# A change to a kernel

A Trainium2 kernel in raw Bass. Each change is traced through the code before it is run; then its result is given, and at the end why.

## The inputs

From the reference program:

~~~python
D_MODEL = 1024
BATCH = 1
SEQ = 256
DEPTH = 1
CHUNK = 64
EPS = 1e-6
A_HEADS = 16
A_HEAD_DIM = 64
A_WIDTH = A_HEADS * A_HEAD_DIM
LEFT_CHUNKS = 8
BAND = (LEFT_CHUNKS + 1) * CHUNK
REL_CLIP = 128
SSM_INNER = 2 * D_MODEL
SSM_HEAD_DIM = 64
SSM_HEADS = SSM_INNER // SSM_HEAD_DIM
SSM_GROUPS = 4
SSM_HPG = SSM_HEADS // SSM_GROUPS
SSM_STATE = 128
CONV_WIDTH = 4
CONV_CH = SSM_INNER + 2 * SSM_GROUPS * SSM_STATE
DT_MIN = 0.001
DT_MAX = 0.1
MEM_LEN = 256
X_HEADS = 4
X_HEAD_DIM = 256
X_WIDTH = X_HEADS * X_HEAD_DIM
N_BRANCH = 3
IN_SPLITS = (
    A_WIDTH,
    2 * A_WIDTH,
    3 * A_WIDTH,
    3 * A_WIDTH + SSM_INNER,
    3 * A_WIDTH + SSM_INNER + CONV_CH,
    3 * A_WIDTH + SSM_INNER + CONV_CH + SSM_HEADS,
    3 * A_WIDTH + SSM_INNER + CONV_CH + SSM_HEADS + X_WIDTH,
)
IN_COLS = 3 * A_WIDTH + SSM_INNER + CONV_CH + SSM_HEADS + X_WIDTH + N_BRANCH * D_MODEL
N_EXPERTS = 32
TOP_K = 4
D_EXPERT = D_MODEL
SWIGLU_LIMIT = 7.0
SWIGLU_ALPHA = 1.702
~~~

The reference program's inputs, by name, type and shape:

~~~text
x: float32 [1, 256, 1024]
mem: float32 [1, 256, 1024]
norm_mix: float32 [1, 1024]
w_in: float32 [1, 1024, 12320]
a_q_gain: float32 [1, 64]
a_k_gain: float32 [1, 64]
a_rel_bias: float32 [1, 16, 257]
conv_w: float32 [1, 4, 3072]
conv_b: float32 [1, 3072]
dt_bias: float32 [1, 32]
a_log: float32 [1, 32]
d_skip: float32 [1, 32]
ssm_norm: float32 [1, 2048]
norm_mem: float32 [1, 1024]
w_mem_kv: float32 [1, 1024, 2048]
x_q_gain: float32 [1, 256]
x_k_gain: float32 [1, 256]
w_br_a: float32 [1, 1024, 1024]
w_br_b: float32 [1, 2048, 1024]
w_br_c: float32 [1, 1024, 1024]
w_out: float32 [1, 1024, 1024]
norm_ffn: float32 [1, 1024]
w_router: float32 [1, 1024, 32]
b_router: float32 [1, 32]
w_gate: float32 [1, 32, 1024, 1024]
b_gate: float32 [1, 32, 1024]
w_up: float32 [1, 32, 1024, 1024]
b_up: float32 [1, 32, 1024]
w_down: float32 [1, 32, 1024, 1024]
b_down: float32 [1, 32, 1024]
~~~

## The kernel

This version passes the check below. Parts that the changes do not touch are left out, as marked.

~~~python
from contextlib import ExitStack
import concourse.bass as bass
from concourse import mybir
P = 128
F32 = mybir.dt.float32
F32R = mybir.dt.float32r
BF16 = mybir.dt.bfloat16
I32 = mybir.dt.int32
U32 = mybir.dt.uint32
ALU = mybir.AluOpType
ACT = mybir.ActivationFunctionType
AX = mybir.AxisListType.X
EPS = 1e-6
D = 1024
T = 256
TT = T // P
KC = D // P
NB = 512
A_HEADS, A_DIM = 16, 64
X_HEADS, X_DIM = 4, 256
MEM = 256
CHUNK = 64
REL_CLIP = 128
INNER = 2048
GROUPS, STATE, SSM_HEADS, SSM_DIM = 4, 128, 32, 64
GW = INNER // GROUPS
CONV_CH = INNER + 2 * GROUPS * STATE
CONV_T = CONV_CH // P
TAPS = 4
EXPERTS, TOP_K = 32, 4
BLK = 64
PASSES = T // BLK
LIMIT, ALPHA = 7.0, 1.702
MASKED = -1e30
LEAST = -87.0
RSQRT_SEED = 1597463007.0
SKEW = T + P
# ... lines 38 to 42 left out
BLOCKS = ([("xbc", 0), ("xbc", 1), ("q", 0), ("xbc", 2), ("xbc", 3), ("q", 1), ("xbc", 4), ("xbc", 5)]
# ... lines 44 to 49 left out
BLOCK_AT = {b: n for n, b in enumerate(BLOCKS)}
QUARTERS = 4
UNITS = QUARTERS * len(BLOCKS)
HALVES = 3
SPLITS = 4
GATES = ("gb", "ga", "gc")
def block_groups():
    out = []
    for name, i in BLOCKS:
        if name == "bb":
            if i % 2 == 1:
                out += [(name, i // 2, h) for h in range(2)]
        else:
            out += [(name, i, h) for h in range(2)]
    return out
GEMM = block_groups()
GEMM_AT = {g: n for n, g in enumerate(GEMM)}
def first(name, i=0):
    return QUARTERS * BLOCK_AT[(name, i)]
def block_end(name, i):
    return first(name, 2 * i + 1 if name == "bb" else i) + QUARTERS
def schedule():
    extra = [[] for _ in range(UNITS + 2)]
    def at(w, *step):
        extra[w].append(step)
# ... lines 75 to 129 left out
    def norm_of_heads(name, squares, sums, root, scale=()):
        for t in range(TT):
            at(squares[t], "square", name, t)
            at(sums[t], "headsum", name, t)
        at(root, "headnorm", name)
        for t, w in enumerate(scale):
            at(w, "headscale", name, t)
# ... lines 137 to 182 left out
N_UNITS = GROUPS * TT
POOL_UNITS = [w for w in range(QUARTERS - 1, UNITS, QUARTERS)
              if not first("z", 0) <= w < block_end("v", 1) and w < first("ba", 0)]
SCHED = schedule()
MISC_GROUPS = {"memT": 1, "hT": 1, "headT": 2, "scores2": 2, "probsT2": 2, "values2": 1, "scores": 1, "probsT": 1, "values": 1, "xsT": 1, "dtT": 1, "dt": 1, "cs": 1, "cb": 1,
               "yT": 2, "mergedT": 2, "outT": 2}
def misc_index():
    at, n = {}, 0
    for step in SCHED:
        at[step] = n
        n += MISC_GROUPS.get(step[0], 0)
        if step[0] == "ssm":
            n += 1 + step[3]
    at["tail"] = n
    at["places"] = n + TT + 1
    at["end"] = n + 2 * TT + 1
    return at
MISC_AT = misc_index()
def values_end(m):
    return MISC_AT[("values", m, m - A_HEADS)] + 1
def ssm_end(u):
    return MISC_AT[("ssm", u, u // TT, u % TT)] + 1 + u % TT
def hybrid_block_kernel(nc, x, mem, g_mix, w_in, w_dt, a_gains, rel_rev, conv_w, conv_b, dt_bias, a_log, d_skip,
                        g_ssm, g_mem, w_mem_kv, x_gains, w_br_a, w_br_b, w_br_c, w_out, norm_ffn, w_router,
                        b_router, w_gate, b_gate, w_up, b_up, w_down, b_down, bias_dram, out):
    with ExitStack() as ctx:
        def sb(name, shape, dt=F32):
            return ctx.enter_context(nc.sbuf_tensor(name, shape, dt))
        sems = {}
        def sem(name):
            if name not in sems:
                sems[name] = ctx.enter_context(nc.semaphore(name))
            return sems[name]
        REGION = 2048
        N_REGIONS = 14
        PART = 2 * NB
        WEIGHTS_END = N_REGIONS * REGION + HALVES * REGION + SPLITS * 2 * PART
        LOWER = 3 * D // 2
        ARENA = WEIGHTS_END + LOWER + P - SSM_HEADS
        base = (nc.sbuf_base + 31) // 32 * 32
        sb("arena", [P, ARENA + 8])
        def placed(name, shape, dt, offset):
            return nc.alloc_sbuf_tensor_at(name, shape, dt, offset=base + 4 * offset)
        S = placed("regions", [P, N_REGIONS + 7, REGION], F32, 0)
        SR = placed("regions_r", [P, N_REGIONS, REGION], F32R, 0)
        halves = placed("halves", [P, HALVES, 4, NB], F32, N_REGIONS * REGION)
        splits = placed("splits", [P, SPLITS, 2, 2, NB], F32R, (N_REGIONS + HALVES) * REGION)
        def by_token(i):
            return S[:, i].rearrange("p (t d) -> p t d", t=TT)
        def by_channel(i):
            return S[:, i].rearrange("p (c t) -> p c t", c=KC)
        def split_pair(hi, lo):
            return [SR[:, r].rearrange("p (c t) -> p c t", c=KC) for r in (hi, lo)]
# ... lines 236 to 268 left out
        after = sb("after", [P, P])
# ... lines 270 to 275 left out
        gmem_sb = sb("gmem_sb", [P, KC])
        gssm_sb = sb("gssm_sb", [P, INNER // P])
        gain2_sb = sb("gain2_sb", [P, KC])
        gain2_rows = sb("gain2_rows", [P, KC])
        ag_sb = sb("ag_sb", [P, 2])
        xg_sb = sb("xg_sb", [P, 4])
        cw_sb = sb("cw_sb", [P, CONV_T, TAPS])
        cb_sb = sb("cb_sb", [P, CONV_T])
        head_rows = sb("head_rows", [P, 4, SSM_HEADS])
        wdt_sb = S[:, 10, 0:KC * SSM_HEADS].rearrange("p (c h) -> p c h", c=KC)
        wr_sb = sb("wr_sb", [P, KC, EXPERTS])
        craw = sb("craw", [P, 2, 2, T + TAPS])
        work = sb("work", [P, 4, NB])
        tmp = sb("tmp", [P, 2, NB])
        cbm = sb("cbm", [P, 2, 384])
        cs_hi, a_rows = tmp[:, 0, 0:T].bitcast(F32R), tmp[:, 0, T:2 * T].rearrange("p (t s r h) -> p t s r h", t=TT, s=2, r=4)
        shade = S[:, 8, 2 * NB:3 * NB].rearrange("p (k l) -> p k l", k=4)
        flat = craw[:].rearrange("p a b t -> p (a b t)")
        cuts = [tmp[:, 1, 0:T], tmp[:, 1, T:2 * T], flat[:, 0:T], flat[:, T:2 * T]]
        spread_l = SR[:, 3].rearrange("p (s t u i) -> p s t u i", s=2, t=TT, u=4)
        spread_r = SR[:, 10].rearrange("p (s t h l) -> p s t h l", s=2, t=TT, h=4)
        stat = sb("stat", [P, 256])
        ss_x, rs_x = stat[:, 0:2], stat[:, 4:6]
        ss_h = stat[:, 8:40]
        mx, rc = stat[:, 40:42], stat[:, 42:44]
# ... lines 301 to 334 left out
        TURNED = {"yT": (ybT, gssm_sb), "memT": (memT, gmem_sb), "hT": (hT, gain1_sb)}
        NORMS = {"q": (q_raw, A_HEADS, rs_q, 0), "k": (k_raw, A_HEADS, ss_h, 1), "kx": (kx_raw, X_HEADS, ss_h, 2),
# ... lines 337 to 340 left out
        yb, xgT = sig[:, 0], sig[:, 1].rearrange("p (c j) -> p c j", c=KC)
        spare = craw[:].rearrange("p a b t -> p (a b t)")
        tables = cbm[:].rearrange("p a n -> p (a n)")
        squares = spare[:, 0:D]
        bias_raw = spare[:, 0:3 * NB // 2]
        bias_cuts = [v.bitcast(BF16) for v in (tables[:, 0:384], dtw[:].rearrange("p a n -> p (a n)"), tables[:, 384:768])]
        pick = sb("pick", [P, BLK], BF16)
        hot = spare[:, 64:64 + TT * BLK].rearrange("p (t j) -> p t j", t=TT)
        hot_w = spare[:, 192:192 + TT * 2 * BLK].rearrange("p (t r j) -> p t r j", t=TT, r=2)
        hot_wT = spare[:, 448:448 + T].rearrange("p (t j) -> p t j", t=TT)
        NPAD = PASSES * EXPERTS + 1
        place4 = tables[:, 0:TT * NPAD].rearrange("p (t i) -> p t i", t=TT)
        weight4 = tables[:, 260:260 + TT * PASSES * EXPERTS].rearrange("p (t i) -> p t i", t=TT)
        picks = tables[:, 520:520 + PASSES * EXPERTS]
        matches = work[:, 2, 0:TT * TOP_K * EXPERTS].rearrange("p (t k e) -> p t k e", t=TT, k=TOP_K)
        matched = work[:, 3, 0:TT * TOP_K * EXPERTS].rearrange("p (t k e) -> p t k e", t=TT, k=TOP_K)
        ps = ctx.enter_context(nc.psum_tensor("ps", [P, 8, NB], F32))
        GEMM_BANKS, EXP_BANK, MISC_BANKS = (0, 1, 2, 3), 7, (4, 5, 6)
        ACC, D_BANK = (0, 1, 2, 3), 7
        X_BANK = MISC_BANKS[MISC_AT["places"] % 3]
        G_BANK, U_BANK = (bank for bank in MISC_BANKS if bank != X_BANK)
        gemm_taken = sem("gemm_taken")
        gain2_landed = sem("gain2_landed")
        misc_ready, misc_taken = sem("misc_ready"), sem("misc_taken")
        exp_ready, exp_taken = sem("exp_ready"), sem("exp_taken")
        landed = [sem(f"half_landed{k}") for k in range(HALVES)]
        bias_landed = [sem(f"bias_landed{k}") for k in range(4)]
        hi_ready, lo_ready, lo_ready_pool = sem("rounded"), sem("rest_by_vector"), sem("rest_by_pool")
        unit_used = sem("quarter_used")
        SLOTS, LOADS = 5, 3
        MATRICES = EXPERTS * LOADS
        ROUND, ROUNDS = 5, 5
        AHEAD, TURNS = 4, ROUND * LOADS // SLOTS
        LATE = MATRICES - 3 * LOADS
        FIRST_PIECES, SECOND_PIECES = (3, 3, 4, 4, 4), (4, 2, 2, 2, 2)
        e_landed = [sem(f"expert_landed{k}") for k in range(SLOTS)]
        e_done = [sem("gate_done"), sem("up_done"), sem("down_done")]
        HALVES_OF = ((0, 4), (4, 8))
        LAST_PIECES = [HALVES_OF] * 6 + [((0, 4), (4, 6), (6, 8)), ((0, 2), (2, 4), (4, 6), (6, 7), (7, 8)),
                                         ((0, 4), (4, 6), (6, 8))]
        piece_landed = [[sem(f"last_landed{k}{n}") for n in range(len(LAST_PIECES[k]))] for k in range(3 * LOADS)]
        again_landed = [sem(f"again_landed{k}") for k in range(LOADS)]
        def landings(slot, turn):
            return 16 * (FIRST_PIECES[slot] + (turn > 0) * SECOND_PIECES[slot] + 2 * (turn > 1) + max(turn - 2, 0))
        MISC_END = MISC_AT["end"]
        COUNT_BANK = EXP_BANK
        GEMM_END = len(GEMM)
        def pool_rests(n):
            return sum(w < n for w in POOL_UNITS)
        def quarter(w):
            m = w // 2
            return halves[:, m % HALVES, 2 * (w % 2):2 * (w % 2) + 2], splits[:, w % SPLITS, 0], splits[:, w % SPLITS, 1]
        def weight_src(name, i):
            def rows(w, c0):
                return w.rearrange("(c p) n -> p c n", p=P)[:, :, c0:c0 + NB]
            if name in ("mk", "mv"):
                return rows(w_mem_kv, (0 if name == "mk" else D) + i * NB)
            if name in ("bc", "ba", "wo"):
                return rows({"bc": w_br_c, "ba": w_br_a, "wo": w_out}[name], i * NB)
            if name == "bb":
                return w_br_b[(i % 2) * D:(i % 2 + 1) * D].rearrange("(c p) n -> p c n", p=P)[
                    :, :, (i // 2) * NB:(i // 2 + 1) * NB]
            c0 = {"q": Q0, "k": K0, "v": V0, "z": Z0, "xbc": XBC0, "qx": QX0,
                  "ga": GATE0, "gb": GATE0 + D, "gc": GATE0 + 2 * D}[name]
            return rows(w_in, c0 + i * NB)
        def interleaved(v):
            return v.rearrange("q (p c) -> q c p", c=4)
        def expert_src(k, e):
            return (w_gate, w_up, w_down)[k][e].rearrange("(p c) n -> p c n", p=P)
        def hidden_of(v, h):
            return v.rearrange("p (m g q) -> p g m q", g=2, q=4)[:, h]
        def bias_of(h):
            return bass.AP(tensor=bias_dram.tensor, offset=h * SKEW, ap=[[1, P], [1, T]])
        def backwards(v):
            (lanes, rows), (step, n) = v.ap
            return bass.AP(tensor=v.tensor, offset=v.offset + step * (n - 1), ap=[[lanes, rows], [-step, n]])
        block = ctx.enter_context(nc.Block())
        @block.sync
        def _(sp):
            def load(m):
                name, i = BLOCKS[m // 2]
                if m >= HALVES:
                    done = 2 * (m - HALVES) + 2
                    sp.wait_ge(lo_ready, done - pool_rests(done))
                    if pool_rests(done):
                        sp.wait_ge(lo_ready_pool, pool_rests(done))
                sp.dma_start(halves[:, m % HALVES], weight_src(name, i)[:, 4 * (m % 2):4 * (m % 2) + 4])\
                    .then_inc(landed[m % HALVES], 16)
            def matrix_load(m, c0=0, c1=KC, signal=None):
                slot, chunks = m % SLOTS, slice(c0, c1)
                sp.dma_start(eslots[slot][:, chunks], expert_src(m % LOADS, m // LOADS)[:, chunks])\
                    .then_inc(signal or e_landed[slot], 16)
            def bias_loads():
                for n, rows in enumerate((b_gate, b_up, b_down)):
                    sp.dma_start(bias_raw[:, 256 * n:256 * (n + 1)], rows.rearrange("e (q c) -> (e q) c", q=4))\
                        .then_inc(sem("bias_landed_raw"), 16)
            def place_bias():
                sp.wait_ge(sem("bias_split"), 5)
                for r in range(3):
                    for q in range(4):
                        sp.dma_start(bias_parts[EXPERTS * r:EXPERTS * (r + 1), :, 256 * q:256 * (q + 1)],
                                     bias_cuts[r][q:P:4].rearrange("e (n c) -> e n c", n=3)).then_inc(sem("bias_placed"), 16)
            sp.dma_start(x_in[:, 0], x[0, 0:P]).then_inc(sem("x_landed0"), 16)
            sp.dma_start(gain1_rows, g_mix.rearrange("(c p) -> c p", p=P)).then_inc(sem("gain_landed"), 16)
            for m in range(2 * len(BLOCKS)):
# ... lines 446 to 453 left out
                if m == 2 * BLOCK_AT[("bb", 1)]:
                    sp.wait_ge(misc_ready, MISC_AT[("yT", 3)] + 2)
                    sp.dma_start(mem_sb, mem.rearrange("a (t p) d -> p (a t) d", p=P)).then_inc(sem("mem_landed"), 16)
                if m == 2 * BLOCK_AT[("gc", 0)]:
                    sp.wait_ge(sem("head_sums"), 4 * TT)
                    bias_loads()
                if m == 2 * BLOCK_AT[("gc", 1)]:
                    sp.wait_ge(misc_ready, values_end(A_HEADS + X_HEADS - 1))
                    matrix_load(0, 0, 2)
                    matrix_load(4, 6, 8)
                if m == 2 * BLOCK_AT[("bc", 1)]:
                    sp.wait_ge(unit_used, first("ba", 1) + 4)
                    matrix_load(1, 2, 6)
                if m == 2 * BLOCK_AT[("wo", 0)]:
# ... lines 468 to 471 left out
                if m == 2 * BLOCK_AT[("ba", 1)]:
                    sp.wait_ge(unit_used, first("mv", 1) + 4)
                    matrix_load(2, 0, 2)
                    matrix_load(1, 6, 8)
                if m == 2 * BLOCK_AT[("ba", 1)] + 1:
                    sp.wait_ge(misc_ready, MISC_AT[("headT", "qx", 1)] + 2)
                    matrix_load(0, 2, 6)
            sp.wait_ge(unit_used, first("bc", 1) + 4)
            matrix_load(0, 6, 8)
            matrix_load(1, 0, 2)
            for done, c0 in ((UNITS - 4, 4), (UNITS - 2, 6), (UNITS, 2)):
                sp.wait_ge(lo_ready, done - pool_rests(done))
                sp.wait_ge(lo_ready_pool, pool_rests(done))
                matrix_load(2, c0, c0 + 2)
            for q in range(QUARTERS):
                sp.wait_ge(unit_used, UNITS - 3 + q)
                matrix_load(3, 2 * q, 2 * q + 2)
            matrix_load(4, 0, 2)
            sp.wait_ge(sem("logits_ready"), TT)
            matrix_load(4, 2, 4)
            sp.wait_ge(sem("h2_ready"), 2 * TT)
            sp.wait_ge(sem("x_opened"), 2 * TT)
            matrix_load(4, 4, 6)
            for n in range(3):
                sp.wait_ge(sem("quarter_done"), n + 1)
                matrix_load(SLOTS, 2 * n, 2 * n + 2)
            sp.wait_ge(e_done[0], 1)
            matrix_load(SLOTS, 6, 8)
            for m in range(SLOTS + 1, 3 * SLOTS):
                freed = m - SLOTS
# ... lines 502 to 505 left out
            def round_loads(j, n0, n1):
                for n in range(n0, n1):
                    m, freed = 3 * SLOTS + n, 2 * SLOTS + n
                    sp.wait_ge(e_done[freed % LOADS], j * ROUND + freed // LOADS + 1)
                    sp.dma_start(eslots[m % SLOTS], expert_src(m % LOADS, j * ROUND + m // LOADS))\
                        .then_inc(e_landed[m % SLOTS], 16)
# ... lines 512 to 521 left out
            with sp.If(n_pass > 1):
                with sp.Fori(1, n_pass) as b:
                    with sp.Fori(0, EXPERTS) as e:
                        for k in range(LOADS):
                            sp.wait_ge(sem("down_done"), b * EXPERTS + e)
                            sp.dma_start(eslots[k], expert_src(k, e)).then_inc(again_landed[k], 16)
            for t in range(TT):
                sp.wait_ge(sem("y_ready"), t + 1)
                sp.dma_start(out[0, t * P:(t + 1) * P, 0:NB], y_out[:, 2 * t]).then_inc(sem("y_stored"), 16)
            sp.wait_ge(sem("y_stored"), 16 * 2 * TT)
        @block.gpsimd
        def _(pool):
# ... lines 534 to 566 left out
            for step in SCHED:
                kind = step[0]
                if kind == "rest" and step[1] in POOL_UNITS:
                    w = step[1]
                    raw, hi, lo = quarter(w)
                    pool.wait_ge(hi_ready, w + 1)
                    pool.tensor_tensor(lo, raw, hi.bitcast(F32), ALU.subtract).then_inc(lo_ready_pool, 1)
            pool.wait_ge(sem("bias_split"), 5)
            pool.memset(hot_wT, 0.0).then_inc(sem("hot_wT_zero"), 1)
        @block.scalar
        def _(act):
            roots = [0]
            def root(width):
                roots[0] += 1
                act.wait_ge(sem("variance"), roots[0])
                act.activation(root_out[:, 0:width], root_in[:, 0:width], ACT.Sqrt).then_inc(sem("root_ready"), 1)
            def exp_group(i):
                act.wait_ge(exp_ready, i + 1)
            def load_bias(h):
                act.dma_start(bias4[:, h % 4], bias_of(h)).then_inc(bias_landed[h % 4], 16)
# ... lines 587 to 593 left out
                    .then_inc(sem("row_squares"), 1)
            root(TT)
            n = 0
            br = 0
            n_gates = 0
            for step in SCHED:
                kind = step[0]
                if kind == "split":
                    w = step[1]
                    raw, hi, lo = quarter(w)
                    if w % 2 == 0:
                        act.wait_ge(landed[w // 2 % HALVES], 16 * (w // 2 // HALVES + 1))
                    if w >= SPLITS:
                        act.wait_ge(unit_used, w - SPLITS + 1)
                    act.activation(hi, raw, ACT.Copy).then_inc(hi_ready, 1)
                elif kind in TURNED:
                    pair, gain = TURNED[kind]
                    if step[1] == 0 and kind == "hT":
                        act.wait_ge(sem("gain_ready"), 1)
                    elif step[1] == 0:
                        act.wait_ge(sem("small_landed"), 16 * 12)
                    for k in range(MISC_GROUPS[kind]):
                        n_misc = MISC_AT[step] + k
                        act.wait_ge(misc_ready, n_misc + 1)
                        for j in range(2):
                            c = 2 * (MISC_GROUPS[kind] * step[1] + k) + j
                            act.activation(pair[0][:, c], ps[:, MISC_BANKS[n_misc % 3], j * T:(j + 1) * T], ACT.Copy,
                                           scale=gain[:, c:c + 1]).then_inc(sem(kind + "_rounded"), 1)
                elif kind == "mergedT":
                    for k in range(MISC_GROUPS[kind]):
                        n_misc = MISC_AT[step] + k
                        c2 = MISC_GROUPS[kind] * step[1] + k
                        act.wait_ge(misc_ready, n_misc + 1)
                        act.activation(mergedT[0][:, 2 * c2:2 * c2 + 2],
                                       ps[:, MISC_BANKS[n_misc % 3], :].rearrange("p (c t) -> p c t", c=2), ACT.Copy)\
# ... lines 629 to 637 left out
                elif kind == "take" and step[1:] != ("bc", 1):
# ... lines 639 to 647 left out
                    for h in range(2):
                        act.wait_ge(unit_used, block_end(name, i))
                        src = ps[:, GEMM_BANKS[n % 4], :]
                        func = ACT.Copy
                        if name in ("q", "k", "v", "qx", "mk", "mv"):
                            dst = {"q": q_raw, "k": k_raw, "v": v_sb, "qx": qx_raw, "mk": kx_raw, "mv": vx}[name][:, h, cols]
                            if h == 0 and name == "mv" and i == 0:
                                act.wait_ge(misc_ready, MISC_AT[("scores2", A_HEADS // 2 - 1)] + 2)
                        elif name == "xbc":
                            j = 2 * i + h
# ... lines 658 to 731 left out
                elif kind == "silu":
                    j = step[1]
                    act.wait_ge(sem("conv_done"), j + 1)
                    if 2 * j < INNER // P:
                        if j >= 2:
                            act.wait_ge(misc_ready, MISC_AT[("xsT", j - 2)] + 1)
                        dst = conv_out[:, j % 2]
                    else:
# ... lines 740 to 748 left out
                elif kind == "xsT":
                    j = step[1]
                    act.wait_ge(misc_ready, MISC_AT[step] + 1)
                    act.activation(S[:, 4:6, j * 256:(j + 1) * 256],
                                   ps[:, MISC_BANKS[MISC_AT[step] % 3], :].rearrange("p (t n) -> p t n", t=TT), ACT.Copy)\
# ... lines 754 to 758 left out
                elif kind == "spread":
                    u, d = step[1], step[4]
                    exp_group(1 + 2 * u + d)
                    if u >= 2:
                        act.wait_ge(misc_ready, ssm_end(u - 2))
                    act.activation(work[:, 2 * (u % 2) + d], ps[:, EXP_BANK, :], ACT.Exp).then_inc(exp_taken, 1)
                elif kind == "ysquare":
                    u, g, t = step[1:]
# ... lines 767 to 771 left out
            for t in range(TT):
# ... lines 773 to 780 left out
                act.wait_ge(sem("second_norm"), t + 1)
                act.wait_ge(unit_used, UNITS - 2 + 2 * t)
                for h in range(2):
                    cols = slice(h * NB, (h + 1) * NB)
                    act.activation(h2[:, t].rearrange("q (c p) -> q c p", c=KC)[:, :, 64 * h:64 * h + 64],
                                   x_sb[:, t, cols].rearrange("q (p c) -> q c p", c=KC), ACT.Copy, scale=rs_2[:, t:t + 1]).then_inc(sem("h2_ready"), 1)
            act.wait_ge(sem("top_shifted"), 1)
            act.activation(e4, e4, ACT.Exp).then_inc(sem("top_exp"), 1)
            act.wait_ge(sem("passes_known"), 1)
            n_pass = act.value_load(npass_i[0:1, 0:1], min_val=1, max_val=PASSES)
            def take_places(i, bank):
                act.wait_ge(sem("hot_wT_ready"), i + 1)
                act.activation(hot_wT, ps[:, bank, 0:T].rearrange("p (t j) -> p t j", t=TT),
                               ACT.Copy).then_inc(sem("scatter_ready"), 1)
            def expert(i, ahead=True, closing=False):
                act.wait_ge(sem("g_ready"), i + 1)
                act.activation(sg_sb, g_sb, ACT.Sigmoid, scale=ALPHA).then_inc(sem("sg_ready"), 1)
                if not closing:
                    take_places(i, D_BANK)
                if ahead:
                    act.wait_ge(sem("rows_gathered"), i + 2)
                    act.wait_ge(sem("gu_ready"), i + 1)
                    act.activation(rows_sb, ps[:, X_BANK, :], ACT.Copy).then_inc(sem("rows_copied"), 1)
                act.wait_ge(sem("actT_out"), i + 1)
                act.activation(actT.rearrange("p c j -> p (c j)"), ps[:, G_BANK, :], ACT.Copy)\
                    .then_inc(sem("actT_ready"), 1)
                if closing:
                    take_places(i, X_BANK)
            with act.Fori(0, EXPERTS - 1) as e:
                expert(e)
            expert(EXPERTS - 1, ahead=False, closing=True)
            with act.If(n_pass > 1):
                with act.Fori(1, n_pass) as b:
                    with act.Fori(0, EXPERTS) as e:
                        expert(b * EXPERTS + e, ahead=False)
            for t in range(TT):
                act.wait_ge(sem("sums_ready"), 2 * t + 2)
                act.activation(y_out[:, 2 * t + 1], ps[:, ACC[2 * t + 1], :], ACT.Copy).then_inc(sem("y_copied"), 1)
                act.wait_ge(sem("y_copied"), t + 1)
                act.dma_start(out[0, t * P:(t + 1) * P, NB:2 * NB], y_out[:, 2 * t + 1]).then_inc(sem("y_stored"), 16)
        @block.vector
        def _(dve):
            chain = [0]
            def link(ins):
                chain[0] += 1
                ins.then_inc(sem("vector_chain"), 1)
                dve.wait_ge(sem("vector_chain"), chain[0])
            misc = [0]
            roots = [0]
            def group():
                misc[0] += 1
                dve.wait_ge(misc_ready, misc[0])
                return MISC_BANKS[(misc[0] - 1) % 3]
            def variance(dst, src, width):
                roots[0] += 1
                dve.tensor_scalar(root_in[:, 0:dst.shape[1]], src, 1.0 / width, EPS, ALU.mult, ALU.add)\
                    .then_inc(sem("variance"), 1)
            def inverse_root(dst):
                n = dst.shape[1]
                v, r = root_in[:, 0:n], root_out[:, 0:n]
                dve.wait_ge(sem("root_ready"), roots[0])
                link(dve.reciprocal(dst, r))
                link(dve.tensor_tensor(r, dst, v, ALU.mult))
                link(dve.tensor_tensor(r, r, dst, ALU.mult))
                link(dve.tensor_scalar(r, r, -0.5, 1.5, ALU.mult, ALU.add))
                return dve.tensor_tensor(dst, dst, r, ALU.mult)
            def rstd(dst, src, width):
                variance(dst, src, width)
                link(inverse_root(dst))
            def rstd_here(dst, src, width):
                n = dst.shape[1]
                v, r = root_in[:, 0:n], root_out[:, 0:n]
# ... lines 853 to 1271 left out
            def add_out(t):
                n = GEMM_AT[("wo", 1, t)]
                dve.wait_ge(sem("wo_first_tile"), 1)
                dve.tensor_tensor(x_sb[:, t, NB:2 * NB], x_sb[:, t, NB:2 * NB], ps[:, GEMM_BANKS[n % 4], :], ALU.add)\
                    .then_inc(gemm_taken, 1)
            def add_half(t, part):
                n = GEMM_AT[("wo", 1, t)]
                cols = slice(NB + part * T, NB + (part + 1) * T)
                dve.wait_ge(unit_used, UNITS)
                dve.tensor_tensor(x_sb[:, t, cols], x_sb[:, t, cols], ps[:, GEMM_BANKS[n % 4], part * T:(part + 1) * T], ALU.add)\
                    .then_inc(*((sem("half_added"), 1) if part == 0 else (gemm_taken, 1)))
            def take_xT(t, c0=4, c1=KC):
                b = group()
                dve.tensor_copy(xT[:, c0:c1, t * P:(t + 1) * P],
                                ps[:, b, 0:(c1 - c0) * P].rearrange("p (c t) -> p c t", c=c1 - c0)).then_inc(misc_taken, 1)
            def norm_begin():
                dve.wait_ge(sem("out_squares"), TT)
                first = ss_part[:, 0:TT]
                dve.tensor_scalar(root_bias, first, 4.0 / D, 4.0 * EPS, ALU.mult, ALU.add).then_inc(sem("root_biased"), TT)
                link(dve.tensor_scalar(root_shift, first, -4.0 / D, -4.0 * EPS, ALU.mult, ALU.add))
            def norm_end(t):
                four_v, root = root_in[:, t:t + 1], root_out[:, t:t + 1]
                rs = rs_2[:, t:t + 1]
                dve.wait_ge(sem("out_squares"), TT + t + 1)
                link(dve.scalar_tensor_tensor(out=four_v, in0=ss_part[:, TT + t:TT + t + 1], scalar=-4.0 / D,
                                              in1=root_shift[:, t:t + 1], op0=ALU.mult, op1=ALU.add))
                dve.wait_ge(sem("twice_rooted"), t + 1)
                link(dve.reciprocal(root, root))
                link(dve.scalar_tensor_tensor(out=four_v, in0=root, scalar=four_v, in1=root, op0=ALU.mult, op1=ALU.mult))
                dve.scalar_tensor_tensor(out=rs, in0=four_v, scalar=3.0, in1=root, op0=ALU.add, op1=ALU.mult)\
                    .then_inc(sem("second_norm"), 1)
# ... lines 1303 to 1316 left out
            def find_first(t):
                b = group()
                dve.wait_ge(sem("chosen_ready"), t + 1)
                dve.tensor_scalar(hot[:, t], iota1[:], ps[:, b, 0:1], chosen[:, t, 0:1], ALU.is_equal, ALU.mult)\
                    .then_inc(sem("hot_ready"), 1)
                dve.tensor_tensor(part[:, t], ps[:, b, 0:EXPERTS], chosen[:, t], ALU.mult).then_inc(misc_taken, 1)
            def column(i):
                return slice(i, i + 1) if isinstance(i, int) else bass.ds(i, 1)
            def find(i):
                for t in range(TT):
                    dve.tensor_scalar(hot[:, t], iota_j[:], place4[:, t, column(i)], None, ALU.is_equal)\
                        .then_inc(sem("hot_ready"), 1)
            def take_gathered(n):
                dve.wait_ge(sem("gather_ready"), n)
                dve.tensor_tensor(xgT, ps[:, X_BANK, :].rearrange("p (c j) -> p c j", c=KC),
                                  gain2_rows[:].unsqueeze(2).to_broadcast([P, KC, BLK]), ALU.mult)\
                    .then_inc(sem("xg_ready"), 1)
            def take_turned(n):
                dve.wait_ge(sem("gather_ready"), n)
                dve.tensor_tensor(xgT.rearrange("p (h c) j -> p h c j", h=2),
                                  ps[:, X_BANK, :].rearrange("p (c h j) -> p h c j", c=4, h=2),
                                  gain2_rows[:].rearrange("p (h c) -> p h c", h=2).unsqueeze(3)
                                  .to_broadcast([P, 2, 4, BLK]), ALU.mult).then_inc(sem("xg_ready"), 1)
            def take_pick(i):
                dve.wait_ge(sem("picks_ready"), 3)
                dve.tensor_copy(pick[0:96], picks[0:96, column(i)].to_broadcast([96, BLK])).then_inc(sem("pick_ready"), 1)
# ... lines 1343 to 1366 left out
            for half in range(2):
                chunks = slice(4 * half, 4 * half + 4)
                dve.tensor_tensor(xgT[:, chunks], ps[:, X_BANK, :].rearrange("p (c h j) -> p h c j", c=4, h=2)[:, half],
                                  gain2_rows[:, chunks].unsqueeze(2).to_broadcast([P, 4, BLK]), ALU.mult)\
                    .then_inc(sem("xg_opened") if half == 0 else sem("xg_ready"), 1)
            take_pick(0)
            dve.memset(yb, 0.0).then_inc(sem("yb_ready"), 1)
            dve.wait_ge(sem("top_exp"), 1)
            link(dve.tensor_reduce(s4, e4, AX, ALU.add))
# ... lines 1376 to 1380 left out
                    .then_inc(sem("vector_chain"), 1)
            dve.wait_ge(sem("vector_chain"), chain[0])
            link(dve.tensor_reduce(wts, matched.rearrange("p t k e -> p t e k"), AX, ALU.add))
            chain[0] += 1 + 2 * PASSES
            dve.memset(place4[:, :, PASSES * EXPERTS:NPAD], -1.0).then_inc(sem("vector_chain"), 1)
            for p in range(PASSES):
                cols = slice(p * EXPERTS, (p + 1) * EXPERTS)
                dve.tensor_scalar(place4[:, :, cols], part, -1.0 - BLK * p, None, ALU.add).then_inc(sem("vector_chain"), 1)
                dve.tensor_copy(weight4[:, :, cols], wts).then_inc(sem("vector_chain"), 1)
            dve.wait_ge(sem("vector_chain"), chain[0])
            dve.wait_ge(sem("passes_known"), 1)
            n_pass = dve.value_load(npass_i[0:1, 0:1], min_val=1, max_val=PASSES)
            def expert(i, ahead=True, picked=False):
                if not picked:
                    take_pick(i)
                for t in range(TT):
                    dve.tensor_scalar(hot_w[:, t], iota2[:], place4[:, t, column(i)], weight4[:, t, column(i)],
                                      ALU.is_equal, ALU.mult).then_inc(sem("hot_w_ready"), 1)
                if ahead:
                    dve.wait_ge(sem("gather_ready"), i + 1)
                    find(i + 1)
                dve.wait_ge(sem("gate_done"), i + 1)
                dve.tensor_scalar(g_sb, ps[:, G_BANK, :], LIMIT, None, ALU.min).then_inc(sem("g_ready"), 1)
                dve.wait_ge(sem("sg_ready"), i + 1)
                dve.wait_ge(sem("g_ready"), i + 1)
                dve.tensor_tensor(gu_sb, g_sb, sg_sb, ALU.mult).then_inc(sem("gu_ready"), 1)
                dve.wait_ge(sem("up_done"), i + 1)
                dve.tensor_scalar(u_sb, ps[:, U_BANK, :], LIMIT, -LIMIT, ALU.min, ALU.max).then_inc(sem("u_ready"), 1)
                dve.wait_ge(sem("u_ready"), i + 1)
                dve.wait_ge(sem("gu_ready"), i + 1)
                dve.scalar_tensor_tensor(out=act_sb.rearrange("q (c p) -> q c p", c=4),
                                         in0=interleaved(u_sb), scalar=1.0, in1=interleaved(gu_sb),
                                         op0=ALU.add, op1=ALU.mult).then_inc(sem("act_ready"), 1)
                if ahead:
                    take_turned(i + 2)
                dve.wait_ge(sem("down_done"), i + 1)
                dve.tensor_copy(yb, ps[:, D_BANK, :]).then_inc(sem("yb_ready"), 1)
            expert(0, picked=True)
            with dve.Fori(1, EXPERTS - 1) as e:
                expert(e)
            expert(EXPERTS - 1, ahead=False)
            with dve.If(n_pass > 1):
                with dve.Fori(1, n_pass) as b:
                    with dve.Fori(0, EXPERTS) as e:
                        i = b * EXPERTS + e
                        dve.wait_ge(sem("gather_ready"), i)
                        find(i)
                        take_gathered(i + 1)
                        expert(i, ahead=False)
            for t in range(TT):
                dve.wait_ge(sem("sums_ready"), 2 * t + 1)
                dve.tensor_copy(y_out[:, 2 * t], ps[:, ACC[2 * t], :]).then_inc(sem("y_ready"), 1)
        @block.tensor
        def _(pe):
            misc = [0]
            def group():
                n = misc[0]
                misc[0] += 1
                if n >= 3:
                    pe.wait_ge(misc_taken, n - 2)
                return MISC_BANKS[n % 3]
            def exp_bank(n):
                if n >= 1:
                    pe.wait_ge(exp_taken, n)
                return EXP_BANK
            def turn(dst, src):
                return pe.transpose(dst, src, ident[:])
            def by_columns(src, c2):
                b = group()
                for j in range(2):
                    for t in range(TT):
                        last = turn(ps[:, b, j * T + t * P:j * T + (t + 1) * P],
                                    src(t)[:, (2 * c2 + j) * P:(2 * c2 + j + 1) * P])
                last.then_inc(misc_ready, 1)
            def three_passes(out, lhs, rhs, start, stop):
                pe.matmul(out, lhs[0], rhs[0], start=start, stop=False, skip_group_check=True)
                pe.matmul(out, lhs[1], rhs[0], start=False, stop=False, skip_group_check=True)
                return pe.matmul(out, lhs[0], rhs[1], start=False, stop=stop, skip_group_check=True)
            def router(t, c0, c1):
                for c in range(c0, c1):
                    last = pe.matmul(ps[:, EXP_BANK, t * EXPERTS:(t + 1) * EXPERTS], xT[:, c, t * P:(t + 1) * P],
                                     wr_sb[:, c], start=(c == 0 and t == 0), stop=(c == KC - 1), skip_group_check=True)
                return last
# ... lines 1464 to 1467 left out
            for step in SCHED:
# ... lines 1469 to 1472 left out
                elif kind == "hT":
                    b = group()
                    for t in range(TT):
                        pe.wait_ge(sem("rows_scaled"), t + 1)
                        for j in range(2):
                            c = 2 * step[1] + j
                            last = turn(ps[:, b, j * T + t * P:j * T + (t + 1) * P], xn[:, t, c * P:(c + 1) * P])
                    last.then_inc(misc_ready, 1)
                elif kind == "gemm":
                    name, i, q, w = step[1:]
# ... lines 1483 to 1683 left out
            def second_tile(q):
                w = first("wo", 1) + q
                hi, lo = quarter(w)[1:]
                b = GEMM_BANKS[GEMM_AT[("wo", 1, 1)] % 4]
                for c in range(2):
                    k = 2 * q + c
                    last = three_passes(ps[:, b, :], (mergedT[0][:, k, P:T], mergedT[1][:, k, P:T]),
                                        (hi[:, c], lo[:, c]), k == 0, k == KC - 1)
                last.then_inc(unit_used, 1)
            def turn_out(t, c0=4, c1=KC):
                b = group()
                for c in range(c0, c1):
                    last = turn(ps[:, b, (c - c0) * P:(c - c0 + 1) * P], x_sb[:, t, c * P:(c + 1) * P])
                last.then_inc(misc_ready, 1)
            def gather():
                for t in range(TT):
                    for c in range(KC):
                        last = pe.matmul(ps[:, X_BANK, c * BLK:(c + 1) * BLK], h2[:, t, c * P:(c + 1) * P], hot[:, t],
                                         start=(t == 0 and c == 0), stop=(t == TT - 1), skip_group_check=True)
                last.then_inc(sem("gather_ready"), 1)
            def gather_rows(t0=0, t1=TT):
                for t in range(t0, t1):
                    for h in range(2):
                        last = pe.matmul(ps[64 * h:64 * h + 64, X_BANK, :], hot[:, t], h2[:, t, h * NB:(h + 1) * NB],
                                         start=t == 0, stop=t == TT - 1, skip_group_check=True)
                if t1 == TT:
                    last.then_inc(sem("rows_gathered"), 1)
            def turn_rows(i):
                pe.wait_ge(sem("rows_copied"), i + 1)
                for c in range(4):
                    last = turn(ps[:, X_BANK, c * P:(c + 1) * P], rows_sb[:, c * P:(c + 1) * P])
                last.then_inc(sem("gather_ready"), 1)
            def open_sum(t, h):
                pe.matmul(ps[:, ACC[2 * t + h], :], ident[:], x_sb[:, t, h * NB:(h + 1) * NB], start=True, stop=False,
                          skip_group_check=True).then_inc(sem("x_opened"), 1)
# ... lines 1719 to 1763 left out
            def scatter(n, signal=None):
                pe.wait_ge(sem("yb_ready"), n + 1)
                for t in range(TT):
                    for h in range(2):
                        rows = slice(64 * h, 64 * h + 64)
                        last = pe.matmul(ps[:, ACC[2 * t + h], :], hot_wT[rows, t], yb[rows], start=False, stop=False,
                                         skip_group_check=True)
                        if signal is not None:
                            last.then_inc(signal, 1)
# ... lines 1773 to 1799 left out
            def turn_places(i, bank=D_BANK):
                pe.wait_ge(sem("hot_w_ready"), i * TT + TT)
                for t in range(TT):
                    last = turn(ps[:, bank, t * P:(t + 1) * P], hot_w[:, t].rearrange("p r j -> p (r j)"))
                last.then_inc(sem("hot_wT_ready"), 1)
            def turn_activation(i):
                pe.wait_ge(sem("act_ready"), i + 1)
                for c in range(4):
                    last = turn(ps[:, G_BANK, c * P:(c + 1) * P], act_sb[:, c * P:(c + 1) * P])
                last.then_inc(sem("actT_out"), 1)
            def down(i, pieces, parts_done=0, closing=False):
                pe.wait_ge(sem("actT_ready"), i + 1)
                if not closing:
# ... lines 1813 to 1826 left out
            def keep_warm(n):
                for c in range(n):
                    pe.matmul(ps[:, X_BANK, c % KC * BLK:(c % KC + 1) * BLK], h2[:, 0, c % KC * P:(c % KC + 1) * P],
                              hot[:, 0], start=True, stop=True, skip_group_check=True)
            def expert(i, loads, ahead=True, parts_done=(0, 0, 0), opening=False, closing=False):
                if opening:
                    pe.wait_ge(sem("xg_opened"), 1)
                else:
                    pe.wait_ge(sem("xg_ready"), i + 1)
                gate_or_up(i, 0, loads[0], parts_done[0], opening)
                if not opening and not closing:
                    scatter(i)
                if not closing:
                    turn_places(i)
                gate_or_up(i, 1, loads[1], parts_done[1])
                if ahead:
                    pe.wait_ge(sem("hot_ready"), i * TT + 2 * TT)
                    gather_rows()
                    turn_activation(i)
                    turn_rows(i + 1)
                elif closing:
                    scatter(i)
                    turn_activation(i)
                    turn_places(i, X_BANK)
                else:
                    keep_warm(KC)
                    turn_activation(i)
                    keep_warm(KC // 2)
                down(i, loads[2], parts_done[2], closing)
            def whole(m, j=0):
                slot, turn = m % SLOTS, m // SLOTS
                return [(slot, 0, KC, e_landed[slot], landings(slot, turn) + 16 * TURNS * j)]
# ... lines 1859 to 1861 left out
                if e == 0:
                    pe.wait_ge(sem("passes_known"), 1)
                    n_pass = pe.value_load(npass_i[0:1, 0:1], min_val=1, max_val=PASSES)
            with pe.Fori(0, ROUNDS) as j:
                for r in range(ROUND):
                    e = AHEAD + r
                    expert(j * ROUND + e, [whole(LOADS * e + k, j) for k in range(LOADS)])
            def in_pieces(k):
                return [((LATE + k) % SLOTS, c0, c1, piece_landed[k][n], 16) for n, (c0, c1) in enumerate(LAST_PIECES[k])]
            for e in range(LATE // LOADS, EXPERTS):
                expert(e, [in_pieces(LOADS * e + k - LATE) for k in range(LOADS)], ahead=e < EXPERTS - 1, closing=e == EXPERTS - 1)
            pe.wait_ge(sem("scatter_ready"), EXPERTS)
            with pe.If(n_pass > 1):
                with pe.Fori(1, n_pass) as b:
                    with pe.Fori(0, EXPERTS) as e:
                        i = b * EXPERTS + e
                        pe.wait_ge(sem("hot_ready"), i * TT + TT)
                        gather()
                        expert(i, [[(k, 0, KC, again_landed[k], ((b - 1) * EXPERTS + e + 1) * 16)] for k in range(LOADS)],
                               ahead=False)
            scatter(n_pass * EXPERTS, sem("sums_ready"))
def kernel(**inputs):
    import numpy as np
    import concourse.bacc as bacc
    from concourse.bass_utils import run_bass_kernel_spmd
    src = {k: np.asarray(v) for k, v in inputs.items()}
    one = {k: v[0] for k, v in src.items() if k not in ("x", "mem")}
    def columns(v):
        return np.ascontiguousarray(v.reshape(-1, P).T)
# ... lines 1891 to 1906 left out
    for name, a in args.items():
        a = np.ascontiguousarray(a)
        arrays["in_" + name] = a
        aps.append(nc.dram_tensor("in_" + name, a.shape, mybir.dt.from_np(a.dtype), kind="ExternalInput").ap())
    aps.append(nc.dram_tensor("bias_rows", (A_HEADS, P * (SKEW + 1)), F32).ap())
    aps.append(nc.dram_tensor("out_0", (1, T, D), F32, kind="ExternalOutput").ap())
# ... lines 1913 to 1916 left out
~~~

## The check

Each version is built for the chip and then run in the instruction-level simulator with its race detector on. The run must end, and the outputs must be finite and agree with the reference within bounds. A version can fail by a data race, a semaphore race, a deadlock, NaN or inf, wrong values, a read of memory that it has not written, or a refusal by the build. The simulator fills memory that was never written with NaN and refuses most reads of bytes that still belong to an earlier tile.

## Change 1, to the kernel above

~~~diff
--- before.py
+++ after.py
@@ -285,7 +285,10 @@
         wdt_sb = S[:, 10, 0:KC * SSM_HEADS].rearrange("p (c h) -> p c h", c=KC)
         wr_sb = sb("wr_sb", [P, KC, EXPERTS])
         craw = sb("craw", [P, 2, 2, T + TAPS])
-        work = sb("work", [P, 4, NB])
+        work_at = (nc.sbuf_base + 31) // 32 * 32
+        sb("work_room", [P, 4 * NB + 8])
+        work = nc.alloc_sbuf_tensor_at("work", [P, 4, NB], F32, offset=work_at)
+        work_r = nc.alloc_sbuf_tensor_at("work_r", [P, 4, NB], F32R, offset=work_at)
         tmp = sb("tmp", [P, 2, NB])
         cbm = sb("cbm", [P, 2, 384])
         cs_hi, a_rows = tmp[:, 0, 0:T].bitcast(F32R), tmp[:, 0, T:2 * T].rearrange("p (t s r h) -> p t s r h", t=TT, s=2, r=4)
@@ -352,8 +355,8 @@
         place4 = tables[:, 0:TT * NPAD].rearrange("p (t i) -> p t i", t=TT)
         weight4 = tables[:, 260:260 + TT * PASSES * EXPERTS].rearrange("p (t i) -> p t i", t=TT)
         picks = tables[:, 520:520 + PASSES * EXPERTS]
-        matches = work[:, 2, 0:TT * TOP_K * EXPERTS].rearrange("p (t k e) -> p t k e", t=TT, k=TOP_K)
-        matched = work[:, 3, 0:TT * TOP_K * EXPERTS].rearrange("p (t k e) -> p t k e", t=TT, k=TOP_K)
+        matches = tmp[:, 0, 0:TT * TOP_K * EXPERTS].rearrange("p (t k e) -> p t k e", t=TT, k=TOP_K)
+        matched = tmp[:, 0, TT * TOP_K * EXPERTS:2 * TT * TOP_K * EXPERTS].rearrange("p (t k e) -> p t k e", t=TT, k=TOP_K)
         ps = ctx.enter_context(nc.psum_tensor("ps", [P, 8, NB], F32))
         GEMM_BANKS, EXP_BANK, MISC_BANKS = (0, 1, 2, 3), 7, (4, 5, 6)
         ACC, D_BANK = (0, 1, 2, 3), 7
@@ -377,7 +380,7 @@
         e_done = [sem("gate_done"), sem("up_done"), sem("down_done")]
         HALVES_OF = ((0, 4), (4, 8))
         LAST_PIECES = [HALVES_OF] * 6 + [((0, 4), (4, 6), (6, 8)), ((0, 2), (2, 4), (4, 6), (6, 7), (7, 8)),
-                                         ((0, 4), (4, 6), (6, 8))]
+                                         ((0, 4), (4, 6), (6, 7), (7, 8))]
         piece_landed = [[sem(f"last_landed{k}{n}") for n in range(len(LAST_PIECES[k]))] for k in range(3 * LOADS)]
         again_landed = [sem(f"again_landed{k}") for k in range(LOADS)]
         def landings(slot, turn):
@@ -389,7 +392,10 @@
             return sum(w < n for w in POOL_UNITS)
         def quarter(w):
             m = w // 2
-            return halves[:, m % HALVES, 2 * (w % 2):2 * (w % 2) + 2], splits[:, w % SPLITS, 0], splits[:, w % SPLITS, 1]
+            raw = halves[:, m % HALVES, 2 * (w % 2):2 * (w % 2) + 2]
+            if w == UNITS - 1:
+                return raw, work_r[:, 0:2], work_r[:, 2:4]
+            return raw, splits[:, w % SPLITS, 0], splits[:, w % SPLITS, 1]
         def weight_src(name, i):
             def rows(w, c0):
                 return w.rearrange("(c p) n -> p c n", p=P)[:, :, c0:c0 + NB]
@@ -483,9 +489,12 @@
                 sp.wait_ge(lo_ready, done - pool_rests(done))
                 sp.wait_ge(lo_ready_pool, pool_rests(done))
                 matrix_load(2, c0, c0 + 2)
-            for q in range(QUARTERS):
+            sp.wait_ge(unit_used, UNITS - 4)
+            matrix_load(3, 6, 8)
+            for q in range(QUARTERS - 1):
                 sp.wait_ge(unit_used, UNITS - 3 + q)
                 matrix_load(3, 2 * q, 2 * q + 2)
+            sp.wait_ge(unit_used, UNITS)
             matrix_load(4, 0, 2)
             sp.wait_ge(sem("logits_ready"), TT)
             matrix_load(4, 2, 4)
@@ -603,7 +612,9 @@
                     raw, hi, lo = quarter(w)
                     if w % 2 == 0:
                         act.wait_ge(landed[w // 2 % HALVES], 16 * (w // 2 // HALVES + 1))
-                    if w >= SPLITS:
+                    if w == UNITS - 1:
+                        act.wait_ge(misc_ready, values_end(A_HEADS + X_HEADS - 1))
+                    elif w >= SPLITS:
                         act.wait_ge(unit_used, w - SPLITS + 1)
                     act.activation(hi, raw, ACT.Copy).then_inc(hi_ready, 1)
                 elif kind in TURNED:
@@ -806,6 +817,8 @@
                     .then_inc(sem("actT_ready"), 1)
                 if closing:
                     take_places(i, X_BANK)
+                    act.wait_ge(sem("down_done"), i + 1)
+                    act.activation(yb[:, T:2 * T], ps[:, D_BANK, T:2 * T], ACT.Copy).then_inc(sem("yb_half_ready"), 1)
             with act.Fori(0, EXPERTS - 1) as e:
                 expert(e)
             expert(EXPERTS - 1, ahead=False, closing=True)
@@ -1390,7 +1403,7 @@
             dve.wait_ge(sem("vector_chain"), chain[0])
             dve.wait_ge(sem("passes_known"), 1)
             n_pass = dve.value_load(npass_i[0:1, 0:1], min_val=1, max_val=PASSES)
-            def expert(i, ahead=True, picked=False):
+            def expert(i, ahead=True, picked=False, closing=False):
                 if not picked:
                     take_pick(i)
                 for t in range(TT):
@@ -1414,11 +1427,12 @@
                 if ahead:
                     take_turned(i + 2)
                 dve.wait_ge(sem("down_done"), i + 1)
-                dve.tensor_copy(yb, ps[:, D_BANK, :]).then_inc(sem("yb_ready"), 1)
+                width = T if closing else NB
+                dve.tensor_copy(yb[:, 0:width], ps[:, D_BANK, 0:width]).then_inc(sem("yb_ready"), 1)
             expert(0, picked=True)
             with dve.Fori(1, EXPERTS - 1) as e:
                 expert(e)
-            expert(EXPERTS - 1, ahead=False)
+            expert(EXPERTS - 1, ahead=False, closing=True)
             with dve.If(n_pass > 1):
                 with dve.Fori(1, n_pass) as b:
                     with dve.Fori(0, EXPERTS) as e:
@@ -1871,6 +1885,7 @@
             for e in range(LATE // LOADS, EXPERTS):
                 expert(e, [in_pieces(LOADS * e + k - LATE) for k in range(LOADS)], ahead=e < EXPERTS - 1, closing=e == EXPERTS - 1)
             pe.wait_ge(sem("scatter_ready"), EXPERTS)
+            pe.wait_ge(sem("yb_half_ready"), 1)
             with pe.If(n_pass > 1):
                 with pe.Fori(1, n_pass) as b:
                     with pe.Fori(0, EXPERTS) as e:
~~~

### Trace

1. Hunks in order.
   - `work` becomes two tensors at one address, F32 and F32R, over a `work_room` of `4 * NB + 8` words.
   - `matches` and `matched` move from `work[:, 2]`, `work[:, 3]` to `tmp[:, 0]`.
   - `LAST_PIECES[8]` gains a fourth piece, hence one more `last_landed` semaphore.
   - `quarter(UNITS - 1)` returns `work_r[:, 0:2]` and `work_r[:, 2:4]`.
   - SP loads chunks 6 to 8 of matrix 3 first, after `unit_used` reaches UNITS-4.
   - The last split on ACT waits on `misc_ready` in place of `unit_used`.
   - The closing expert's copy out of `D_BANK` is halved between DVE and ACT, with the new semaphore `yb_half_ready`, for which PE waits.

2. Space and shape of `work`. `work_at` is rounded up to 32 bytes from the base before the room is reserved. The two views take 4*512*4 = 8192 bytes and the room is 8224, so a shift of up to 31 bytes fits. Growth is 32 bytes per partition, too small for a sum. `work_r[:, 0:2]` is [P, 2, 512], the shape of `splits[:, s, 0]`. The tensor carries F32R as `splits` does, so ACT still rounds on its write, `hi.bitcast(F32)` still works, and `hi[:, c]`, `lo[:, c]` in `second_tile` keep their meaning.

3. Who computes the rest of unit UNITS-1? `POOL_UNITS` admits only w below `first("ba", 0)`; `second_tile` shows `wo` 1 as the final block, after `ba`. So this rest counts in `lo_ready`, on DVE, in left-out lines. Neither `pool_rests` nor its counts change.

4. Can the last split overwrite `work` while it is in use? The printed users are the `spread` writes `work[:, 2 * (u % 2) + d]`, which are freed by `ssm_end(u)`. The new wait is `misc_ready >= values_end(A_HEADS + X_HEADS - 1)`, the last attention group. SP waits for `MISC_AT[("yT", 3)] + 2` before the memory load that feeds the cross heads, and the last `ssm` feeds those yT groups. The threshold therefore lies beyond `ssm_end(7)`. PE matmuls complete in program order, so that count also means the earlier PE reads of `work` are finished. Aliases of `work` in lines 337 to 340 are left out and cannot be judged.

5. Could the new ACT wait deadlock? Before loading `gc` 1, SP already executes `sp.wait_ge(misc_ready, values_end(A_HEADS + X_HEADS - 1))`. The half holding unit UNITS-1 is loaded after that. The preceding even unit in the same half waits for `landed`, so the threshold has been reached before ACT gets to the new wait. It adds no cycle.

6. Matrix 3, chunks 6 to 8. In the old loop q=3 waited for UNITS, so these bytes belonged to the last quarter's split slot, (UNITS-1) % 4 = 3. That slot's last tenant is now unit UNITS-5, and `unit_used >= UNITS-4` says five-from-last is finished. q=0, 1, 2 wait UNITS-3, UNITS-2, UNITS-1 for units UNITS-4, -3, -2, in slots 0, 1, 2: each is freed by its own count. The explicit wait for UNITS before `matrix_load(4, 0, 2)` restores what q=3 supplied. SP has already passed `lo_ready` for UNITS in the preceding loop, so the early load is not blocked by itself.

7. Does the changed piece order matter to the reader? Slot 3 still receives four pieces, and `FIRST_PIECES[3]` = 4. `whole(3)` waits for 64, the complete total. Lines 1859 to 1861, which open the first experts, are left out; a partial count there cannot be checked.

8. `matches` and `matched`: TT*TOP_K*EXPERTS = 2*4*32 = 256 words each, 512 together, exactly `tmp[:, 0]`. The printed aliases there, `cs_hi` and `a_rows`, belong to the state-space part. `cuts` uses `tmp[:, 1]` and `flat`. No printed late user of row 0 collides. `choose`, which fills `matches`, is left out.

9. `LAST_PIECES[8]` is (0,4), (4,6), (6,7), (7,8). The semaphore list is built from its length, and `in_pieces(8)` enumerates the same tuple with 16 per piece. Matrix 7 already uses single-chunk pieces, though through `gate_or_up`; `down` is partly left out. Its printed signature takes the pieces as a list.

10. The closing copy. With i = 31, ACT waits `down_done >= 32`, the same threshold as DVE. DVE writes `yb[:, 0:256]`, ACT writes `yb[:, 256:512]`. Does ACT overwrite something PE still reads? PE issues `scatter(31)` before `down(31)`, and matmuls complete in order, so `down_done` 32 covers those reads. `scatter(31)` waited for `yb_ready` 32, so DVE's previous full write is ordered as well.

11. Readers of the halves. PE waits `yb_half_ready >= 1` after the closing expert and before both the optional passes and the final scatter. `scatter(32)` waits `yb_ready >= 33`: one memset plus 32 copies. Both halves are covered. With n_pass > 1, DVE's full write waits for `down_done` 33, issued by PE after the new wait, so ACT's half is ordered before it. `turn_places(32)` rewrites `D_BANK` only after `scatter(32)` and the new wait, so both bank reads are done. The increment happens once and nothing else meets the wait.

12. Bank 7 is read by two engines at once: DVE columns 0 to 255, ACT columns 256 to 511, both released by the same increment. The Trainium skill's PSUM page says that any two engines on one bank and quadrant collide, reads against reads included, even at disjoint columns. Nothing printed separates these two reads. On silicon this is a hazard. In the check, the accesses are reads of disjoint bytes with no writer among them, which a detector of memory races has no conflicting write to report; whether its bank rule includes two readers is not settled by the code. This is the one open fault.

13. Neighbours on ACT. Before the new copy, `take_places(31, X_BANK)` increments `scatter_ready`, so PE's wait for 32 is met independently. `down(31)` depends on `actT_ready`, which ACT issues earlier, so ACT's new wait closes no cycle.

14. Weighing. Slot reuse, counts and ordering close on printed lines. The riskiest new access is ACT's write of the upper half of `yb`, closed for PE by `pe.wait_ge(sem("yb_half_ready"), 1)`. The main doubt is the simultaneous read of bank 7, which would be B; after it come unseen aliases of `work` and `tmp`. The forecast is a pass, with B as the leading alternative.

Verdict before the run: it passes the check (chance of passing: 66 in 100).

### Result

The version failed with a data race.

~~~text
PsumBankConflict: PSUM bank conflict (core 0): Activation READ(ps) and the earlier DVE READ(ps) both use PSUM bank 7, partitions 0-31, and nothing orders them: the earlier instruction is DVE instruction #1148 and engine Activation is only synchronized with DVE instructions through #1147.
Prior Instruction I-3353 : DVE TensorCopy wait:S[down_done]>=32 out=[dt.float32@sig_set:[[1024, 128], [1, 256]]] in=[dt.float32@ps_set+3584:[[4096, 128], [1, 256]]]  update:S[yb_ready]++1
Current Instruction I-1598 : ACT Activation wait:S[down_done]>=32 out=[dt.float32@sig_set+256:[[1024, 128], [1, 256]]] in=[dt.float32@ps_set+3840:[[4096, 128], [1, 256]], 0, 1, 0] func=ActivationFunctionType.Copy  update:S[yb_half_ready]++1
~~~

## Trying a fix

Step 12 found this: DVE's #1148 (I-3353) and ACT's I-1598 both wait only for `down_done>=32`, then read bank 7. ACT knows DVE through #1147. ACT must await `yb_ready` 33, counting #1148; that keeps the column halves and needs no new semaphore.

~~~diff
--- before.py
+++ after.py
@@ -819,4 +819,5 @@
                     take_places(i, X_BANK)
                     act.wait_ge(sem("down_done"), i + 1)
+                    act.wait_ge(sem("yb_ready"), i + 2)
                     act.activation(yb[:, T:2 * T], ps[:, D_BANK, T:2 * T], ACT.Copy).then_inc(sem("yb_half_ready"), 1)
             with act.Fori(0, EXPERTS - 1) as e:
~~~

The memset and 32 copies bring `yb_ready` to 33, so `i + 2` with i = 31 counts DVE's closing read. DVE never waits for `yb_half_ready`, so no cycle arises. A 34th increment needs `down_done` 33, which PE issues after `yb_half_ready`, hence after ACT's wait. What remains is a hidden fault in the final scatter or the output values, since this stop came near the end of the kernel; a pass is likely. Chance of passing: 87 in 100.

The patched version passed the check.

The run confirms the fault and the patch, which cures it: ACT's read now follows DVE's closing copy. The patched version was not run on a chip. It keeps both halves but gives up the overlap of the two reads. Giving the engines different quadrants, partitions 0-63 and 64-127, would keep them concurrent; no run tried that. The other hunks passed only together, so none is proven alone.

## Why change 1 failed

The Trainium skill's PSUM page decides the case: two engines may not access one bank and quadrant at once, reads against reads and disjoint columns included. Before the change DVE alone read `D_BANK` after the closing expert's `down_done` until its copy was counted in `yb_ready`; ACT's closing `take_places` reads `X_BANK`. The fault is not one of the check alone: on a chip the page measured `PSUM_COLLISION` and mostly wrong data for overlapping ScalarE and VectorE reads. This kernel was not run on a chip.

The trace in hindsight. Step 12 found the exact pair and the rule, then set them aside. It said "whether its bank rule includes two readers is not settled by the code", and leaned on a detector that looks for a write against another access. The page cited in that step includes two reads, and nothing printed orders them, which was enough to forecast a failure. Step 14 is false where it says that "Slot reuse, counts and ordering close on printed lines": no printed line orders these two reads, and it lowered them to a doubt.

Step 11 is sound on data order: `yb_ready` and `yb_half_ready` do cover both halves for PE. That orders the copies before PE's later work, not the two reads of the bank against each other.

Step 4 takes the place of the attention group after the last `ssm` from SP's load order; `misc_index` follows `SCHED`, whose construction is partly left out, so that stays likely, not shown. The patched version keeps that wait.

To carry over. When two engines access PSUM, as when a copy out of it is split between ScalarE and VectorE, check whether both accesses touch one bank and quadrant. If they do, something must order one after the completion of the other; disjoint columns and the absence of a writer do not excuse it.
